# A change to a kernel

A Trainium2 kernel in raw Bass. Each change is traced through the code before it is run; then its result is given, and at the end why.

## The inputs

From the reference program:

~~~python
D_MODEL = 2048
BATCH = 1
SEQ = 256
DEPTH = 1
HEAD_DIM = 128
NSA_HEADS = 8
NSA_KV_GROUPS = 2
NSA_HEADS_PER_GROUP = NSA_HEADS // NSA_KV_GROUPS
NSA_WIDTH = NSA_HEADS * HEAD_DIM
NSA_KV = NSA_KV_GROUPS * HEAD_DIM
NSA_BRANCHES = 3
CMP_BLOCK = 32
CMP_STRIDE = 16
CMP_HIDDEN = 512
SEL_BLOCK = 64
N_SELECT = 16
WINDOW = 512
DIFF_HEADS = 4
DIFF_QK_DIM = 128
DIFF_V_DIM = 2 * DIFF_QK_DIM
DIFF_WIDTH = DIFF_HEADS * DIFF_V_DIM
MIX_WIDTH = NSA_WIDTH + DIFF_WIDTH
IN_SIZES = (NSA_WIDTH,
            NSA_KV, NSA_KV,
            NSA_KV, NSA_KV,
            NSA_KV, NSA_KV,
            NSA_HEADS * NSA_BRANCHES,
            NSA_WIDTH,
            2 * DIFF_HEADS * DIFF_QK_DIM,
            2 * DIFF_HEADS * DIFF_QK_DIM,
            DIFF_WIDTH,
            DIFF_WIDTH)
IN_WIDTH = sum(IN_SIZES)
Q_BLOCK = 128
ROPE_THETA = 10000.0
NORM_EPS = 1e-6
SUBLN_EPS = 1e-5
NEG_INF = -1e30
FORCE_SCORE = 1e9
kernel_name = 'hymba_nsa_diffattn_hybrid'
def setup_inputs(seed: int = 0) -> dict:
    key = jax.random.key(seed)
    ks = jax.random.split(key, 16)
    f32 = jnp.float32
    nrm = lambda k, shape, s: jax.random.normal(k, shape, f32) * s
    return {
        'x': nrm(ks[0], (BATCH, SEQ, D_MODEL), 1.0),
        'norm_w': 1.0 + nrm(ks[1], (DEPTH, D_MODEL), 0.01),
        'w_in': nrm(ks[2], (DEPTH, D_MODEL, IN_WIDTH), D_MODEL ** -0.5),
        'cmp_pos': nrm(ks[3], (DEPTH, CMP_BLOCK, HEAD_DIM), 0.1),
        'cmp_k_w1': nrm(ks[4], (DEPTH, CMP_BLOCK * HEAD_DIM, CMP_HIDDEN), (CMP_BLOCK * HEAD_DIM) ** -0.5),
        'cmp_k_w2': nrm(ks[5], (DEPTH, CMP_HIDDEN, HEAD_DIM), CMP_HIDDEN ** -0.5),
        'cmp_v_w1': nrm(ks[6], (DEPTH, CMP_BLOCK * HEAD_DIM, CMP_HIDDEN), (CMP_BLOCK * HEAD_DIM) ** -0.5),
        'cmp_v_w2': nrm(ks[7], (DEPTH, CMP_HIDDEN, HEAD_DIM), CMP_HIDDEN ** -0.5),
        'lam_q1': nrm(ks[8], (DEPTH, DIFF_QK_DIM), 0.1),
        'lam_k1': nrm(ks[9], (DEPTH, DIFF_QK_DIM), 0.1),
        'lam_q2': nrm(ks[10], (DEPTH, DIFF_QK_DIM), 0.1),
        'lam_k2': nrm(ks[11], (DEPTH, DIFF_QK_DIM), 0.1),
        'subln_w': 1.0 + nrm(ks[12], (DEPTH, DIFF_V_DIM), 0.01),
        'w_out': nrm(ks[13], (DEPTH, MIX_WIDTH, D_MODEL), MIX_WIDTH ** -0.5),
        'final_norm_w': 1.0 + nrm(ks[14], (D_MODEL,), 0.01),
    }
def setup_inputs(seed=0):
    import zlib
    import numpy as np
    out = dict(_drawn_inputs(seed))
    spreads = {}
    factors = {'norm_w': 8.0,
     'cmp_pos': 5.129,
     'lam_q1': 2.807,
     'lam_k1': 3.762,
     'lam_q2': 2.878,
     'subln_w': 8.0,
     'final_norm_w': 5.568}
    for name, (base, spread) in spreads.items():
        noise = np.random.default_rng([zlib.crc32(name.encode()), seed]).standard_normal(out[name].shape)
        drawn = base * np.exp(spread * noise) if base else spread * noise
        out[name] = __import__('jax').numpy.asarray(drawn.astype(out[name].dtype))
    for name, factor in factors.items():
        out[name] = (out[name] * factor).astype(out[name].dtype)
    return out
~~~

## The kernel

This version passes the check below. Parts that the changes do not touch are left out, as marked.

~~~python
from contextlib import ExitStack
import numpy as np
import concourse.bass as bass
from concourse import mybir
P = 128
D_MODEL, SEQ, HEAD = 2048, 256, 128
TT = SEQ // P
KT = D_MODEL // P
CH = 4
NB = 512
CMP_BLOCK, CMP_STRIDE, CMP_HIDDEN = 32, 16, 512
N_CMP = (SEQ - CMP_BLOCK) // CMP_STRIDE + 1
# ... lines 13 to 25 left out
BLOCKS = [("kc", "vc"), ("ks", "kw"), ("vs", "vw"), ("qa", 0), ("qa", 1), ("qb", 0), ("kb", 0), ("qb", 1),
          ("kb", 1), ("vb", 0), ("vb", 1), ("za", 0), ("za", 1), ("zb", 0), ("zb", 1)]
N_IN = len(BLOCKS)
N_OUT = D_MODEL // NB
_in = [("in", b, j) for b in range(N_IN) for j in range(KT // CH)]
_cmp = [(w, 0, j) for w in ("ck", "cv") for j in range(CMP_BLOCK // CH)]
STREAM = [("in", b, j) for b, j in ((0, 0), (1, 0), (0, 1), (1, 1), (0, 2), (0, 3), (1, 2), (1, 3))] + _in[8:9]
for _i in range(0, 16, 2):
    STREAM += _in[9 + max(_i - 1, 0):10 + _i] + _cmp[_i:_i + 2]
STREAM += _in[24:]
STREAM += [("out", n, j) for n in range(N_OUT) for j in range(KT // CH)]
N_CHUNKS = len(STREAM)
LAST = {s[:2]: c for c, s in enumerate(STREAM)}
HALVED = [c for c, s in enumerate(STREAM) if s[0] not in ("ck", "cv")]
PLACE = {c: i for i, c in enumerate(HALVED)}
ROWS = [c for c, s in enumerate(STREAM) if s[0] in ("ck", "cv")]
ROW_PLACE = {c: i for i, c in enumerate(ROWS)}
# ... lines 43 to 61 left out
RAW, SPLIT, ROW_RAW = 4, 3, 2
# ... lines 63 to 71 left out
def program(nc, stream, w_gate, xT, x, norm_w, cmp_pos, ck_w2, cv_w2, lam, subln_w, final_w, consts, out):
    f32, f32r, bf16 = mybir.dt.float32, mybir.dt.float32r, mybir.dt.bfloat16
    ALU, ACT, AX = mybir.AluOpType, mybir.ActivationFunctionType, mybir.AxisListType
    with ExitStack() as ctx:
# ... lines 76 to 83 left out
        r_x = region(4 * TT * D_MODEL)
        x_nat = sb("x_nat", [P, TT, D_MODEL], at=r_x)
        pT_lo = sb("pT_lo", [P, 3, NB], f32r, at=r_x)
        va_lo = sb("va_lo", [P, TT, NB], f32r, at=r_x + 4 * 3 * NB)
        hT = [sb("hT_hi", [P, KT, SEQ], f32r), sb("hT_lo", [P, KT, SEQ], f32r)]
        raw = sb("raw", [P, RAW, CH * NB])
        whi = sb("whi", [P, SPLIT, CH * NB], f32r)
        wlo = sb("wlo", [P, SPLIT, CH * NB], f32r)
# ... lines 92 to 94 left out
        stage = sb("stage", [P, TT, NB], at=r_s)
        stage2 = sb("stage2", [P, TT, NB], at=r_s + 4096)
        sq = sb("sq", [P, D_MODEL], at=r_s)
# ... lines 98 to 102 left out
        nw = sb("nw", [P, KT])
# ... lines 104 to 106 left out
        row_raw = sb("row_raw", [P, ROW_RAW, CH * NB], at=r1)
# ... lines 108 to 118 left out
        fw = sb("fw", [P, D_MODEL], at=r1 + 16384)
        xTs = sb("xTs", [P, KT, SEQ], at=r2)
# ... lines 121 to 126 left out
        mixT = [[sb("mixA_hi", [P, 8, SEQ], f32r, at=r2), sb("mixA_lo", [P, 8, SEQ], f32r, at=r2 + 8192)],
# ... lines 128 to 134 left out
        gwf = sb("gwf", [P, KT, N_GATE], at=r_e)
        gw = sb("gw", [P, KT, 32], at=r_e + 4 * KT * N_GATE)
        pT = sb("pT_hi", [P, 3, NB], f32r, at=r_p)
        junk = sb("junk", [P, 2, NB], at=r_p)
# ... lines 139 to 148 left out
        half = const[:, C_HALF:C_HALF + 4]
# ... lines 150 to 154 left out
        ssy, rsy = small[:, 42:50], small[:, 50:52]
        ssyt, ssyl = small[:, 52:54], small[:, 54:58]
# ... lines 157 to 162 left out
        S = bank("S", 3)
        O = bank("O", 2)
        def acc_bank(n):
            return S[:, 0, :] if n == 3 else acc[n if n < 3 else (n - 4) % 3][:, :]
        def last_use(n):
            return None if n < 4 else n - 4 if n < 7 else n - 3
        def sem(name):
            return ctx.enter_context(nc.semaphore(name))
        raw_in = [sem(f"raw_in{i}") for i in range(RAW)]
        row_in = [sem(f"row_in{i}") for i in range(ROW_RAW)]
        hi_ready, lo_ready = sem("hi_ready"), sem("lo_ready")
        chunk_used = sem("chunk_used")
        xT_in = [sem(f"xT_in{i}") for i in range(len(X_PIECES))]
        w_in = [sem(f"w_in{i}") for i in range(len(W_PIECES))]
        nw_in, warm_ready, x_in, const_in, subw_in, fw_in, w2_in, gw_in, lam_in = (
            sem(n) for n in ("nw_in", "warm_ready", "x_in", "const_in", "subw_in", "fw_in", "w2_in", "gw_in", "lam_in"))
        h_hi, h_lo = sem("h_hi"), sem("h_lo")
        first_hi, first_lo = sem("first_hi"), sem("first_lo")
        x_squared, rstd_steps, tables = sem("x_squared"), sem("rstd_steps"), sem("tables")
        acc_done = sem("acc_done")
        acc_read = {"v": sem("acc_read_v"), "s": sem("acc_read_s")}
        rope_ready = sem("rope_ready")
        kvc_turned, kvc_taken = sem("kvc_turned"), sem("kvc_taken")
        heads_turned, z_turned = sem("heads_turned"), sem("z_turned")
        mask_ready = sem("mask_ready")
        blk_zero, blk_sum = sem("blk_zero"), sem("blk_sum")
        hid_done, hid_taken, hid_turned, hid_act = (sem(n) for n in ("hid_done", "hid_taken", "hid_turned", "hid_act"))
        cmp_out, kcmp_ready, vbd_ready = sem("cmp_out"), sem("kcmp_ready"), sem("vbd_ready")
        gw_ready, g_done, g_taken, g_turned, g_exp = (
            sem(n) for n in ("gw_ready", "g_done", "g_taken", "g_turned", "g_exp"))
        lam_sums, lam_exp = sem("lam_sums"), sem("lam_exp")
        scores_done, max_ready, exp_done, probs_ready = (
            sem(n) for n in ("scores_done", "max_ready", "exp_done", "probs_ready"))
        probs_turned, pT_hi_ready, pT_lo_ready, pv_done, o_taken = (
            sem(n) for n in ("probs_turned", "pT_hi_ready", "pT_lo_ready", "pv_done", "o_taken"))
        cs_done, cs_masked, cs_shift, ce_done, pc_ready, pc_turned, pcT_ready = (
# ... lines 199 to 207 stand in the diff
        def reads(engine, uses):
            return sum(engine in READERS[n // TT] for n in range(uses))
        def values(b, t):
            at = slice(0, NB) if b == 2 else slice((b - 9) * NB, (b - 8) * NB)
            return [m[:, t, at] for m in ((va, va_lo) if b == 2 else (vb, vb_lo))]
        def block_of(c):
            kind, b, _ = STREAM[c]
            return b if kind == "in" else N_IN + b
        def turned(b):
            return SQ // 2 * ROPE.index(b)
        def ends(c):
            return c in LAST.values()
        def wait_used(eng, c):
            if c in (K_END, V_END):
                eng.wait_ge(hid_done, 1 + (STREAM[c][0] == "cv"))
            elif ends(c):
                eng.wait_ge(acc_done, TT * (block_of(c) + 1))
            else:
                eng.wait_ge(chunk_used, sum(not ends(i) for i in range(c + 1)))
        def firsts(c, k):
            return sum(c2 < c or (c2 == c and k2 <= k) for c2, k2, n in W_PIECES if k2 + n < CH)
# ... lines 229 to 233 left out
        def _(sp):
            for i, (c, k, n) in enumerate(W_PIECES):
                if (c, k) in ((0, 0), (2, 0)):
                    x_piece(sp, 0 if c == 0 else 3)
                sp.dma_start(raw[:, c, k * NB:(k + n) * NB], stream[c, :, k * NB:(k + n) * NB]).then_inc(w_in[i], 16)
            x_piece(sp, 4)
            x_piece(sp, 5)
            for c in LOADS:
                if c in ROW_PLACE:
                    m = ROW_PLACE[c]
                    if m >= ROW_RAW:
                        wait_used(sp, ROWS[m - ROW_RAW])
                    sp.dma_start(row_raw[:, m % ROW_RAW, :], stream[c, :, :]).then_inc(row_in[m % ROW_RAW], 16)
                    continue
                n = PLACE[c]
                sp.wait_ge(hi_ready, n - RAW + 1)
                sp.wait_ge(lo_ready, n - RAW + 1)
                if c == RELOAD:
                    sp.wait_ge(pv_done, TT * N_UNITS)
                    sp.dma_start(x_nat[:, :, :], x.rearrange("(t p) d -> p t d", p=P)).then_inc(x_in, 16)
                sp.dma_start(raw[:, n % RAW, :], stream[c, :, :]).then_inc(raw_in[n % RAW], 16)
                if RAW < c <= RAW + TT:
                    t = c - RAW - 1
                    sp.dma_start(x_nat[:, t, :], x[t * P:(t + 1) * P, :]).then_inc(x_in, 16)
            for n in (1, 0, 2, 3):
                if n:
                    sp.wait_ge(y_out_v, n)
# ... lines 261 to 270 stand in the diff
                link.n += 1
                ins.then_inc(pstep, 1)
                pool.wait_ge(pstep, link.n)
            link.n = 0
            pool.memset(const16[:, :], 0.0).then_inc(mask_ready, 1)
            pool.wait_ge(mask_ready, 1)
            pool.affine_select(out=ident16, in_=ident16, compare_op=ALU.not_equal, fill=1.0, base=0,
                               pattern=[[-1, P]], channel_multiplier=1).then_inc(mask_ready, 1)
            pool.affine_select(out=mask16, in_=mask16, compare_op=ALU.is_ge, fill=NEG, base=0,
                               pattern=[[-1, P]], channel_multiplier=1).then_inc(mask_ready, 1)
            for w in ("ck", "cv"):
                pool.memset(blkf[w][:, :, :, N_CMP:NC], 0.0).then_inc(blk_zero, 1)
# ... lines 283 to 285 left out
            link(pool.tensor_scalar(ssq, ssq, 1.0 / D_MODEL, NORM_EPS, ALU.mult, ALU.add))
            pool.tensor_tensor(rstd, ssq, half[:, 0:2], ALU.pow).then_inc(rstd_steps, 1)
            pool.wait_ge(rstd_steps, 1)
            pool.tensor_scalar(nrstd, rstd, -1.0, 0.0, ALU.mult, ALU.add).then_inc(rstd_steps, 1)
            def rope_sum(b):
                w = 2 * HEAD if b == 0 else NB
                for t in range(TT):
                    pool.wait_ge(acc_read["v"], reads("v", TT * b + t + 1))
                    pool.tensor_tensor(stage[:, t, 0:w], stage[:, t, 0:w], stage2[:, t, 0:w], ALU.add)\
                        .then_inc(rope_ready, 1)
            def head_norm(u):
# ... lines 297 to 301 left out
                link(pool.tensor_scalar(rsb, ssb, f / (2 * HEAD), SUBLN_EPS * f, ALU.mult, ALU.add))
                pool.tensor_tensor(rsb, rsb, half, ALU.pow).then_inc(ob_rstd, 1)
# ... lines 304 to 306 left out
                head_norm(u)
            pool.wait_ge(fw_in, 16)
            for n in range(N_OUT - 1):
                for t in range(TT):
                    pool.wait_ge(acc_read["v"], reads("v", TT * (N_IN + n) + t + 1))
                    pool.wait_ge(y_squared, TT * n + t + 1)
                    y = x_nat[:, t, n * NB:(n + 1) * NB]
                    pool.tensor_tensor(y, y, fw[:, n * NB:(n + 1) * NB], ALU.mult).then_inc(yw_ready, 1)
            for t in range(TT):
                pool.wait_ge(y_squared, TT * (N_OUT - 1))
                ss = ssyt[:, t:t + 1]
                link(pool.tensor_scalar(ss, ssy[:, 4 * t:4 * t + 1], 1.0, NORM_EPS, ALU.mult, ALU.add))
# ... lines 319 to 330 stand in the diff
            x_piece(act, 1)
            x_piece(act, 2)
            act.wait_ge(warm_ready, 1)
            act.activation(small[:, 60:61], warm[:, 0:1], ACT.Copy)
            def split_hi(c):
                n = PLACE[c]
                act.wait_ge(raw_in[n % RAW], 16 * (n // RAW))
                wait_used(act, HALVED[n - SPLIT])
                act.activation(whi[:, n % SPLIT, :], raw[:, n % RAW, :], ACT.Copy).then_inc(hi_ready, 1)
            def split_hi_piece(i):
                c, k, n = W_PIECES[i]
                act.wait_ge(w_in[i], 16)
                if c >= SPLIT and k == 0:
                    wait_used(act, c - SPLIT)
                act.activation(whi[:, c % SPLIT, k * NB:(k + n) * NB], raw[:, c, k * NB:(k + n) * NB], ACT.Copy)\
                    .then_inc(hi_ready if k + n == CH else first_hi, 1)
            def h_hi_piece(k):
                act.activation(hT[0][:, k, :], xTs[:, k, :], ACT.Copy, scale=nw[:, k:k + 1]).then_inc(h_hi, 1)
            def x_hi(c, i):
                if c in H_AT:
                    k = CH * H_AT[c] + i
                    for p, (k0, _) in enumerate(X_PIECES):
# ... lines 353 to 355 left out
            def start(c):
                for i in range(CH):
                    x_hi(c, i)
                    for p, (c2, k2, _) in enumerate(W_PIECES):
                        if (c2, k2) == (c, i):
                            split_hi_piece(p)
            def use_done(b, t):
                act.wait_ge(acc_done, TT * b + t + 1)
                return acc_bank(TT * b + t)
            def take_vc():
                for t in range(TT):
                    a = use_done(0, t)
                    act.activation(stage[:, t, NB // 2:NB], a[:, NB // 2:NB], ACT.Copy, scale=rstd[:, t:t + 1])\
                        .then_inc(acc_read["s"], 1)
            def take_v(b, t):
                a = use_done(b, t)
                dst = values(b, t)[0]
                act.activation(dst, a[:, :], ACT.Copy, scale=rstd[:, t:t + 1]).then_inc(acc_read["s"], 1)
            def take_kvc():
                for t in range(TT):
                    act.wait_ge(kvc_turned, t + 1)
                    act.activation(kvcT[:, :, t * P:(t + 1) * P], S[:, 1 + t, :].rearrange("p (h q) -> p h q", h=4), ACT.Copy)\
# ... lines 378 to 393 left out
            def exps(u):
                for t in range(TT):
                    act.wait_ge(max_ready, TT * u + t + 1)
                    for i in range(4):
                        src = S[:, 0, i * P:(i + 1) * P] if t == 0 else \
                            S[:, 1 + i // 2, (i % 2) * SEQ:(i % 2 + 1) * SEQ]
                        act.activation((e0 if t == 0 else e1)[:, i, :], src, ACT.Exp,
                                       bias=nmax[:, 4 * t + i:4 * t + i + 1],
                                       accum_out=sums[:, 4 * t + i:4 * t + i + 1]).then_inc(exp_done, 1)
            def take_pT(u):
# ... lines 404 to 406 left out
                for k in range(3):
                    act.wait_ge(probs_turned, 3 * u + k + 1)
                    act.activation(pT[:, k, 0:w], S[:, k, 0:w], ACT.Copy).then_inc(pT_hi_ready, 1)
# ... lines 410 to 414 left out
            def square_ob(u):
                for t in range(TT):
                    act.wait_ge(pv_done, TT * u + t + 1)
                    for h in range(2):
# ... lines 419 to 422 left out
                        act.activation(junk[:, t, h * SEQ:(h + 1) * SEQ], O[:, t, h * SEQ:(h + 1) * SEQ], ACT.Square,
                                       accum_out=ssb[:, j:j + 1]).then_inc(ob_squared, 1)
            def silu_z(b, t):
                k = b - 11
                a = use_done(b, t)
                if k:
                    act.wait_ge(z_turned, SQ // 2 * k)
                act.activation(stage[:, t, :], a[:, :], ACT.Silu, scale=rstd[:, t:t + 1])\
                    .then_inc(acc_read["s"], 1)
            def mix_hi_part(b):
                k = b - 11
                for t in range(TT):
                    d = mixT[k // 2][0][:, 4 * (k % 2):4 * (k % 2) + 4, t * P:(t + 1) * P]
# ... lines 436 to 438 left out
                    else:
                        act.wait_ge(z_turned, SQ // 2 * (k + 1))
                        src = zT[k][:, :, t * P:(t + 1) * P]
                    act.activation(d, src, ACT.Copy).then_inc(mix_hi, 1)
            def square_y(n, t):
                act.wait_ge(acc_read["v"], reads("v", TT * (N_IN + n) + t + 1))
                if n:
                    act.wait_ge(y_squared, TT * (n - 1) + t + 1)
                else:
                    act.wait_ge(ob_squared, 8)
                act.activation(junk[:, t, :], x_nat[:, t, n * NB:(n + 1) * NB], ACT.Square, scale=D_MODEL ** -0.5,
# ... lines 450 to 461 stand in the diff
            act.dma_start(posT[:, :], cmp_pos).then_inc(const_in, 16)
            start(1)
            def take(c, t):
                for b in (2, 9, 10):
                    if c == LAST["in", b]:
                        take_v(b, t)
                for b in range(11, N_IN):
                    if c == LAST["in", b]:
                        silu_z(b, t)
            for c in range(N_CHUNKS):
                take(c - 1, 1)
# ... lines 473 to 477 left out
                elif c in PLACE and PLACE[c] + 2 < len(HALVED):
                    for i in range(CH):
                        x_hi(c + 2, i)
                    split_hi(HALVED[PLACE[c] + 2])
# ... lines 482 to 489 left out
                if c == 5:
                    act.wait_ge(x_in, 16 * TT)
                    for t in range(TT):
                        if t:
                            act.wait_ge(x_squared, t)
                        act.activation(sq[:, :], x_nat[:, t, :], ACT.Square, accum_out=ssq[:, t:t + 1])\
# ... lines 496 to 502 left out
                if c == GATE_TURN + 1:
                    act.wait_ge(g_turned, 1)
                    for t in range(TT):
                        act.activation(gate[:, t, :], S[:, 1, 32 * t:32 * t + N_GATE], ACT.Exp, scale=nrstd[:, t:t + 1])\
# ... lines 507 to 523 left out
                if c == CMP_SCORES_AT + 5:
                    act.wait_ge(pc_turned, 1)
                    act.activation(pcT[:, :, :], S[:, 0, 0:SEQ].rearrange("p (t q) -> p t q", t=TT), ACT.Copy)\
# ... lines 527 to 540 left out
                if c == UNIT_AT[-1] + 6:
                    act.wait_ge(pv_done, TT * N_UNITS)
                    act.dma_start(fw[:, :], final_w.partition_broadcast(P)).then_inc(fw_in, 16)
                for b in range(11, N_IN):
                    if c == MIX_AT[b]:
                        mix_hi_part(b)
                for n in range(N_OUT - 1):
                    if c == LAST["out", n] + 2:
                        for t in range(TT):
                            square_y(n, t)
                take(c, 0)
            for t in range(TT):
                square_last(t)
# ... lines 554 to 563 stand in the diff
                link.n += 1
                ins.then_inc(vstep, 1)
                dve.wait_ge(vstep, link.n)
            link.n = 0
            dve.memset(warm[:, :], 1.0).then_inc(warm_ready, 1)
            def split_lo(c):
                n = PLACE[c]
                dve.wait_ge(hi_ready, n + 1)
                dve.tensor_tensor(wlo[:, n % SPLIT, :], raw[:, n % RAW, :], whi[:, n % SPLIT, :].bitcast(f32), ALU.subtract)\
                    .then_inc(lo_ready, 1)
            def x_lo(c, i):
                if c in H_AT:
                    k = CH * H_AT[c] + i
                    dve.wait_ge(h_hi, k + 1)
                    dve.scalar_tensor_tensor(hT[1][:, k, :], xTs[:, k, :], nw[:, k:k + 1], hT[0][:, k, :].bitcast(f32),
                                             ALU.mult, ALU.subtract).then_inc(h_lo, 1)
            def start(c):
                for i in range(CH):
                    x_lo(c, i)
                    for c2, k2, n in W_PIECES:
                        if (c2, k2) == (c, i):
                            last = k2 + n == CH
# ... lines 586 to 589 left out
                            at = slice(k2 * NB, (k2 + n) * NB)
                            dve.tensor_tensor(wlo[:, c % SPLIT, at], raw[:, c, at], whi[:, c % SPLIT, at].bitcast(f32),
                                              ALU.subtract).then_inc(lo_ready if last else first_lo, 1)
            def use_done(b, t):
                dve.wait_ge(acc_done, TT * b + t + 1)
                return acc_bank(TT * b + t)
            def rope(b, t):
# ... lines 597 to 599 left out
                a = use_done(b, t)
# ... lines 601 to 611 left out
                dve.scalar_tensor_tensor(stage[:, t, 0:w].rearrange("p (h d) -> p h d", d=HEAD // 2),
                                         a[:, 0:w].rearrange("p (h d) -> p h d", d=HEAD // 2), f, c3, ALU.mult, ALU.mult)
                dve.scalar_tensor_tensor(s4[:, :, 0, :], a4[:, :, 1, :], -f, s3, ALU.mult, ALU.mult)
                dve.scalar_tensor_tensor(s4[:, :, 1, :], a4[:, :, 0, :], f, s3, ALU.mult, ALU.mult)\
                    .then_inc(acc_read["v"], 1)
            def turn(dst, rows, done):
                for i in rows:
                    for j in range(4):
                        src = stage[SQ * i:SQ * (i + 1), :, :].rearrange("p t (h d) -> p t h d", h=4)
                        out = dst[SQ * j:SQ * (j + 1), :, :].rearrange("p h (t q) -> p t h q", t=TT)
                        dve.transpose(out[:, :, :, SQ * i:SQ * (i + 1)], src[:, :, :, SQ * j:SQ * (j + 1)])\
                            .then_inc(done, 1)
# ... lines 624 to 645 left out
            def maxes(u):
                for t in range(TT):
                    dve.wait_ge(scores_done, TT * u + t + 1)
                    dve.wait_ge(mask_ready, 3)
                    src = S[:, 0, :].rearrange("p (m k) -> p m k", m=4) if t == 0 else \
                        S[:, 1:3, :].rearrange("p b (m k) -> p (b m) k", m=2)
                    last = src[:, :, t * P:(t + 1) * P]
                    link(dve.tensor_tensor(last, last, mask16.unsqueeze(1).to_broadcast([P, 4, P]), ALU.add))
                    dve.tensor_reduce(nmax[:, 4 * t:4 * t + 4], src, AX.X, ALU.max, negate=True).then_inc(max_ready, 1)
            def take_v_lo(b, t):
                a = use_done(b, t)
# ... lines 657 to 662 left out
                dve.scalar_tensor_tensor(lo, a[:, :], rstd[:, t:t + 1], hi.bitcast(f32), ALU.mult, ALU.subtract)\
                    .then_inc(acc_read["v"], 1)
            def take_pT_lo(u):
# ... lines 666 to 668 left out
                for k in range(3):
                    dve.wait_ge(pT_hi_ready, 3 * u + k + 1)
                    dve.tensor_tensor(pT_lo[:, k, 0:w], S[:, k, 0:w], pT[:, k, 0:w].bitcast(f32), ALU.subtract)\
                        .then_inc(pT_lo_ready, 1)
            def weights(u):
                g, br = unit_a(u)
                dve.wait_ge(exp_done, 8 * (u + 1))
                link(dve.reciprocal(coef, sums))
                link(dve.tensor_tensor(coef.rearrange("p (t h) -> p t h", t=TT), coef.rearrange("p (t h) -> p t h", t=TT),
                                       gate[:, :, :].rearrange("p t (h b) -> p t h b", b=3)[:, :, 4 * g:4 * g + 4, br],
                                       ALU.mult))
                for t in range(TT):
                    e = e0 if t == 0 else e1
                    for i in range(4):
                        dve.tensor_scalar(e[:, i, :], e[:, i, :], coef[:, 4 * t + i:4 * t + i + 1], None, ALU.mult)\
                            .then_inc(probs_ready, 1)
            def weights_b(u):
                dve.wait_ge(exp_done, 8 * (u + 1))
                link(dve.reciprocal(coef, sums))
                c3 = coef.rearrange("p (t m h) -> p t m h", t=TT, m=2)[:, :, 1, :]
                link(dve.tensor_scalar(c3, c3, nlam, None, ALU.mult))
                for t in range(TT):
                    e = e0 if t == 0 else e1
                    for i in (2, 3):
                        last = dve.tensor_scalar(e[:, i, :], e[:, i, :], coef[:, 4 * t + i:4 * t + i + 1], None, ALU.mult)
                    link(last)
                    for i in range(2):
                        dve.scalar_tensor_tensor(e[:, i, :], e[:, i, :], coef[:, 4 * t + i:4 * t + i + 1], e[:, 2 + i, :],
                                                 ALU.mult, ALU.add).then_inc(probs_ready, 1)
            def take_ob(u):
# ... lines 699 to 701 left out
                for t in range(TT):
                    for h in range(2):
                        j = 2 * t + h
                        dve.scalar_tensor_tensor(ob[:, t, (2 * k + h) * SEQ:(2 * k + h + 1) * SEQ],
                                                 O[:, t, h * SEQ:(h + 1) * SEQ], rsb[:, j:j + 1], subw[:, :],
                                                 ALU.mult, ALU.mult).then_inc(ob_ready, 1)
            def gate_ob(b):
                k = b - 13
                dve.wait_ge(ob_ready, 8)
                for t in range(TT):
                    dve.wait_ge(acc_read["s"], reads("s", TT * b + t + 1))
                    dve.tensor_tensor(stage[:, t, :], stage[:, t, :], ob[:, t, k * NB:(k + 1) * NB], ALU.mult)\
                        .then_inc(zb_ready, 1)
            def mix_a(b):
                k = b - 11
                dve.wait_ge(z_turned, SQ // 2 * (k + 1))
                for t in range(TT):
# ... lines 719 to 721 left out
                    dve.tensor_tensor(stage2[:, t, :].rearrange("p (h q) -> p h q", h=4),
                                      oaT[:, t, 4 * k:4 * k + 4, :], zT[k][:, :, t * P:(t + 1) * P],
                                      ALU.mult).then_inc(mix_f, 1)
            def mix_lo_part(b):
                k = b - 11
                for t in range(TT):
                    hi, lo = (m[:, 4 * (k % 2):4 * (k % 2) + 4, t * P:(t + 1) * P] for m in mixT[k // 2])
# ... lines 729 to 731 left out
            def residual(n, t):
                a = use_done(N_IN + n, t)
                y = x_nat[:, t, n * NB:(n + 1) * NB]
                dve.tensor_tensor(y, a[:, :], y, ALU.add).then_inc(acc_read["v"], 1)
            def take(c, t):
# ... lines 737 to 742 left out
                for n in range(N_OUT - 1):
# ... lines 744 to 747 left out
            for c in range(N_CHUNKS):
# ... lines 749 to 755 left out
                if c == 6:
                    dve.wait_ge(rstd_steps, 2)
                    dve.wait_ge(const_in, 32)
                    for t in range(TT):
                        for tab in (cos, sin):
                            dve.tensor_scalar(tab[:, t, :], tab[:, t, :], rstd[:, t:t + 1], None, ALU.mult)\
# ... lines 762 to 767 left out
                elif c in PLACE and PLACE[c] + 2 < len(HALVED):
                    for i in range(CH):
                        x_lo(c + 2, i)
                    split_lo(HALVED[PLACE[c] + 2])
# ... lines 772 to 775 left out
                for k, w in enumerate(("ck", "cv")):
                    if c == (8, 13)[k]:
# ... lines 778 to 781 left out
                        dve.tensor_tensor(blkf[w][:, :, :, 0:N_CMP], src,
                                          posT[:, :].unsqueeze(2).unsqueeze(3).to_broadcast([P, CMP_BLOCK, 2, N_CMP]),
                                          ALU.add).then_inc(blk_sum, 1)
                if c == 7:
# ... lines 786 to 788 left out
                    dve.tensor_tensor(gw[:, :, 0:N_GATE], gwf[:, :, :], nw[:, :].unsqueeze(2).to_broadcast([P, KT, N_GATE]),
                                      ALU.mult).then_inc(gw_ready, 1)
                if c == 11:
                    dve.wait_ge(lam_in, 16)
                    lv = lamv[:, :, :].rearrange("p (m s) d -> p m s d", m=2)
                    link(dve.tensor_tensor(lamp[:, :, :], lv[:, :, 0, :], lv[:, :, 1, :], ALU.mult))
                    dve.tensor_reduce(lamd, lamp[:, :, :], AX.X, ALU.add).then_inc(lam_sums, 1)
                if c == GATE_TURN + 2:
                    dve.wait_ge(g_exp, TT)
                    link(dve.tensor_scalar(gate[:, :, :], gate[:, :, :], 1.0, None, ALU.add))
                    link(dve.reciprocal(gate[:, :, :], gate[:, :, :]))
                    dve.wait_ge(lam_exp, 1)
                    link(dve.scalar_tensor_tensor(nlam, lamd[:, 1:2], -LAMBDA_INIT, lamd[:, 0:1], ALU.add, ALU.subtract))
                if c == CMP_SCORES_AT + 1:
                    cst = cs[:, :, :, :].rearrange("p t h n -> p (t h) n")
                    dve.wait_ge(cs_done, TT)
                    for t in range(TT):
                        dve.tensor_tensor(cs[:, t, :, :], S[:, 0, t * P:(t + 1) * P].rearrange("p (h n) -> p h n", h=8),
                                          cadd[:, t:t + 1, :].to_broadcast([P, 8, NC]), ALU.add).then_inc(cs_masked, 1)
                    dve.wait_ge(cs_masked, TT)
                    link(dve.tensor_reduce(cstat[:, 0, :], cst[:, :, 0:N_CMP], AX.X, ALU.max))
                    dve.tensor_tensor(cst, cst, cstat[:, 0, :].unsqueeze(2).to_broadcast([P, TT * 8, NC]), ALU.subtract)\
                        .then_inc(cs_shift, 1)
                if c == VALUES_AT + 1:
                    dve.wait_ge(cmp_out, 2)
                    dve.tensor_tensor(vbd[:, :, :], O[:, 0, P:2 * P].unsqueeze(1).to_broadcast([P, 8, P]),
                                      headmask.unsqueeze(2).to_broadcast([P, 8, P]), ALU.mult).then_inc(vbd_ready, 1)
                if c == CMP_SCORES_AT + 3:
                    cet = ce[:, :, :, :].rearrange("p t h n -> p (t h) n")
                    dve.wait_ge(ce_done, 1)
                    link(dve.tensor_reduce(cstat[:, 0, :], cet[:, :, 0:N_CMP], AX.X, ALU.add))
                    link(dve.reciprocal(cstat[:, 1, :], cstat[:, 0, :]))
                    c3 = cstat[:, 1, :].rearrange("p (t h) -> p t h", t=TT)
                    g0 = gate[:, :, :].rearrange("p t (h b) -> p t h b", b=3)[:, :, :, 0]
                    link(dve.tensor_tensor(c3, c3, g0, ALU.mult))
                    for t in range(TT):
                        last = dve.tensor_tensor(ce[:, t, :, :], ce[:, t, :, :], c01[:, t:t + 1, :].to_broadcast([P, 8, NC]),
                                                 ALU.mult)
                    link(last)
                    dve.tensor_tensor(cet, cet, cstat[:, 1, :].unsqueeze(2).to_broadcast([P, TT * 8, NC]), ALU.mult)\
# ... lines 829 to 842 left out
                for b in Z:
                    if c == Z_AT[b] and b < Z[-1]:
                        if b == 13:
                            gate_ob(b)
                        turn_z(b, range(0, 2))
                    if c == Z_AT[b] + 1 and b < Z[-1]:
                        turn_z(b, range(2, 4))
                    if c == MIX_AT[b]:
                        if b < 13:
                            mix_a(b)
                        mix_lo_part(b)
                take(c, 0)
# ... lines 855 to 871 stand in the diff
                for n2 in range(1, N_OUT):
                    y = x_nat[:, t, n2 * NB:(n2 + 1) * NB]
                    yw = y if n2 < n else stage[:, t, :]
                    dve.tensor_scalar(y, yw, rsy[:, t:t + 1], None, ALU.mult).then_inc(y_out_v, 1)
        @block.tensor
        def _(pe):
            shared = {"units": 0, "pT": 0}
            def products(c, tiles=(0, 1)):
                kind, _, j = STREAM[c]
                b = block_of(c)
                if c < 4:
                    return first_products(c)
                s = PLACE[c] % SPLIT
                if c in H_AT:
                    pe.wait_ge(h_hi, CH * (j + 1))
                    pe.wait_ge(h_lo, CH * (j + 1))
                pe.wait_ge(hi_ready, PLACE[c] + 1)
                pe.wait_ge(lo_ready, PLACE[c] + 1)
# ... lines 890 to 892 left out
                for t in tiles:
# ... lines 894 to 897 left out
                    for i in range(CH):
                        k = CH * j + i
                        if kind == "in":
                            xh, xl = (h[:, k, t * P:(t + 1) * P] for h in hT)
                        else:
                            xh, xl = (m[:, k % 8, t * P:(t + 1) * P] for m in mixT[k // 8])
                        wh, wl = whi[:, s, i * NB:(i + 1) * NB], wlo[:, s, i * NB:(i + 1) * NB]
                        pe.matmul(acc_bank(n), xh, wh, start=k == 0, stop=False)
                        pe.matmul(acc_bank(n), xh, wl, start=False, stop=False)
                        last = pe.matmul(acc_bank(n), xl, wh, start=False, stop=k == KT - 1)
                    if k == KT - 1:
# ... lines 909 to 914 stand in the diff
                    k = CH * j + i
                    piece = [(c2, k2, n) for c2, k2, n in W_PIECES if (c2, k2) == (c, i)]
                    wh, wl = (w[:, c % SPLIT, i * NB:(i + 1) * NB] for w in (whi, wlo))
                    xh, xl = ([h[:, k, t * P:(t + 1) * P] for t in range(TT)] for h in hT)
                    pe.wait_ge(h_hi, k + 1)
                    for _, k2, n in piece:
                        pe.wait_ge(hi_ready if k2 + n == CH else first_hi, c + 1 if k2 + n == CH else firsts(c, k2))
                    for t in range(TT):
                        pe.matmul(acc_bank(TT * b + t), xh[t], wh, start=k == 0, stop=False)
                    pe.wait_ge(h_lo, k + 1)
                    for t in range(TT):
                        pe.matmul(acc_bank(TT * b + t), xl[t], wh, start=False, stop=False)
                    for _, k2, n in piece:
                        pe.wait_ge(lo_ready if k2 + n == CH else first_lo, c + 1 if k2 + n == CH else firsts(c, k2))
                    for t in range(TT):
                        last = pe.matmul(acc_bank(TT * b + t), xh[t], wl, start=False, stop=False)
                last.then_inc(chunk_used, 1)
            def products_cmp(c):
                kind, _, j = STREAM[c]
# ... lines 934 to 938 left out
                for i in range(CH):
                    last = pe.matmul(O[32 * i:32 * (i + 1), k, :],
                                     blkf[kind][:, CH * j + i, :, :].rearrange("p g n -> p (g n)"),
                                     row_raw[:, m % ROW_RAW, i * NB:(i + 1) * NB], start=j == 0, stop=j == CMP_BLOCK // CH - 1,
                                     tile_position=(0, 32 * i))
                last.then_inc(hid_done if ends(c) else chunk_used, 1)
            def banks_free():
                if shared["units"]:
                    pe.wait_ge(exp_done, 8 * shared["units"])
                if shared["pT"]:
                    pe.wait_ge(pT_lo_ready, 3 * shared["pT"])
            def turn_kvc():
                pe.wait_ge(const_in, 32)
                for t in range(TT):
                    pe.wait_ge(rope_ready, t + 1)
                    pe.wait_ge(acc_read["s"], t + 1)
                    for h in range(4):
                        last = pe.transpose(S[:, 1 + t, h * P:(h + 1) * P], stage[:, t, h * P:(h + 1) * P], ident)
                    last.then_inc(kvc_turned, 1)
            def gate_products():
                pe.wait_ge(gw_ready, 1)
                for k in range(KT):
                    i = k % 4
                    last = pe.matmul(O[32 * i:32 * (i + 1), 1, 0:SEQ], gw[:, k, :], xTs[:, k, :], start=k < 4,
                                     stop=k >= KT - 4, tile_position=(0, 32 * i))
                last.then_inc(g_done, 1)
            def turn_gates():
                pe.wait_ge(g_taken, 1)
                pe.wait_ge(kvc_taken, TT)
                banks_free()
                for t in range(TT):
                    for i in range(4):
                        last = pe.matmul(S[32 * i:32 * (i + 1), 1, 32 * t:32 * t + N_GATE],
# ... lines 972 to 998 left out
            def cmp_scores(t):
                if t == 0:
                    banks_free()
                    pe.wait_ge(kcmp_ready, 1)
                    pe.wait_ge(heads_turned, turned(4))
                for h in range(8):
                    for i in range(4):
                        last = pe.matmul(S[32 * i:32 * (i + 1), 0, (8 * t + h) * NC:(8 * t + h + 1) * NC],
# ... lines 1007 to 1010 left out
            def turn_cmp():
                banks_free()
                pe.wait_ge(pc_ready, 1)
                for t in range(TT):
                    last = pe.transpose(S[:, 0, t * P:(t + 1) * P], ce[:, t, :, :].rearrange("p h n -> p (h n)"), ident)
                last.then_inc(pc_turned, 1)
            def scores(u):
# ... lines 1018 to 1023 left out
                banks_free()
# ... lines 1025 to 1027 left out
                for t in range(TT):
                    w = (t + 1) * P
                    for i, (q, k) in enumerate(maps):
                        dst = S[:, 0, i * P:(i + 1) * P] if t == 0 else S[:, 1 + i // 2, (i % 2) * SEQ:(i % 2 + 1) * SEQ]
# ... lines 1032 to 1034 left out
            def turn_probs(u):
                a = u < N_A
                banks_free()
# ... lines 1038 to 1042 left out
                for k, (t, kt) in enumerate(((0, 0), (1, 0), (1, 1))):
# ... lines 1044 to 1046 left out
                    for i in range(n):
                        last = pe.transpose(S[:, k, i * P:(i + 1) * P], e[:, i, kt * P:(kt + 1) * P], ident)
                    last.then_inc(probs_turned, 1)
                shared["pT"] = u + 1
            def pv_a(u):
                g, br = unit_a(u)
                first, lastu = u % 2 == 0, u % 2 == 1
# ... lines 1054 to 1058 left out
                for t in range(TT):
                    for kt in range(t + 1):
                        pe.wait_ge(pT_lo_ready, 3 * u + t + kt + 1)
                        vh, vl = (v[:, kt, (2 * (br - 1) + g) * P:(2 * (br - 1) + g + 1) * P] for v in (va, va_lo))
                        pe.matmul(O[:, t, :], vh, pT[:, t + kt, :], start=first and kt == 0, stop=False)
# ... lines 1064 to 1091 left out
            for i in range(WARM_UP):
                pe.matmul(acc_bank(0)[:, 0:P], warm[:, :], warm[:, :], start=True, stop=True)
            for c in range(N_CHUNKS - SPLIT):
                if STREAM[c][0] in ("ck", "cv"):
# ... lines 1096 to 1110 left out
                if c == KEYS_AT:
                    cmp_keys()
                if c == VALUES_AT:
                    cmp_values()
                if c == CMP_SCORES_AT + 4:
                    turn_cmp()
                for u in range(N_UNITS):
                    if c == UNIT_AT[u] + 3:
                        turn_probs(u)
                    if c == UNIT_AT[u] + 4:
                        (pv_a if u < N_A else pv_b)(u)
                for u in range(N_UNITS):
# ... lines 1123 to 1130 stand in the diff
    inv = f(THETA) ** (-np.arange(0, HEAD, 2, dtype=f) / f(HEAD))
    ang = (pos[:, None] * inv[None, :]).astype(f)
    c = np.zeros((P, C_N), f)
    rows = lambda a: a.reshape(TT, P, -1).transpose(1, 0, 2).reshape(P, -1)
    c[:, C_COS:C_COS + 128] = rows(np.cos(ang))
    c[:, C_SIN:C_SIN + 128] = rows(np.sin(ang))
    c[:, C_ID:C_ID + P] = np.eye(P, dtype=f)
    n = np.arange(NC)
    seen = (n * CMP_STRIDE + CMP_BLOCK - 1 <= np.arange(SEQ)[:, None]) & (n < N_CMP)
    c[:, C_CADD:C_CADD + 32] = rows(np.where(seen, 0.0, NEG).astype(f))
    c[:, C_C01:C_C01 + 32] = rows(seen.astype(f))
    c[:, C_SEL:C_SEL + 32] = np.tile(np.eye(32, dtype=f), (4, 1))
# ... lines 1143 to 1145 left out
def kernel(x, norm_w, w_in, cmp_pos, cmp_k_w1, cmp_k_w2, cmp_v_w1, cmp_v_w2, lam_q1, lam_k1, lam_q2, lam_k2,
# ... lines 1147 to 1152 left out
        at, w = COLS[name]
        return w_in[:, at:at + w] if part is None else w_in[:, at + part * NB:at + (part + 1) * NB]
    def chunks(w):
        return w.reshape(-1, CH, P, NB).transpose(0, 2, 1, 3).reshape(-1, P, CH * NB)
    parts = {("in", b): chunks(np.concatenate([cols(s[0]), cols(s[1])], axis=1) if isinstance(s[1], str) else cols(*s))
             for b, s in enumerate(BLOCKS)}
    parts["ck", 0], parts["cv", 0] = chunks(a(cmp_k_w1)[0]), chunks(a(cmp_v_w1)[0])
    parts.update({("out", n): chunks(w_out[:, n * NB:(n + 1) * NB]) for n in range(N_OUT)})
    tiles = lambda w: a(w.reshape(-1, P, w.shape[-1]).transpose(1, 0, 2))
    arrays = {
        "stream": a(np.stack([parts[k, b][j] for k, b, j in STREAM])),
# ... lines 1164 to 1166 left out
        "norm_w_t": a(a(norm_w)[0].reshape(KT, P).T),
# ... lines 1168 to 1177 left out
    res = nc.dram_tensor("result", (SEQ, D_MODEL), mybir.dt.float32, kind="ExternalOutput").ap()
    program(nc, *args, res)
    r = run_bass_kernel_spmd(nc, [arrays], core_ids=[0])
    return r.results[0]["result"].reshape(1, SEQ, D_MODEL)
~~~

## The check

Each version is built for the chip and then run in the instruction-level simulator with its race detector on. The run must end, and the outputs must be finite and agree with the reference within bounds. A version can fail by a data race, a semaphore race, a deadlock, NaN or inf, wrong values, a read of memory that it has not written, or a refusal by the build. The simulator fills memory that was never written with NaN and refuses most reads of bytes that still belong to an earlier tile.

## Change 1, to the kernel above

~~~diff
--- before.py
+++ after.py
@@ -199,9 +199,9 @@
             sem(n) for n in ("cs_done", "cs_masked", "cs_shift", "ce_done", "pc_ready", "pc_turned", "pcT_ready"))
         ob_squared, ob_rstd, ob_ready = (sem(n) for n in ("ob_squared", "ob_rstd", "ob_ready"))
         zb_ready, mix_f, mix_hi, mix_lo = (sem(n) for n in ("zb_ready", "mix_f", "mix_hi", "mix_lo"))
-        y_squared, yw_ready, y_rstd, y_out_s, y_out_v = (
-            sem(n) for n in ("y_squared", "yw_ready", "y_rstd", "y_out_s", "y_out_v"))
-        y_half, yw_last = sem("y_half"), sem("yw_last")
+        y_squared, yw_ready, y_sum, y_rstd, y_out_s, y_out_v = (
+            sem(n) for n in ("y_squared", "yw_ready", "y_sum", "y_rstd", "y_out_s", "y_out_v"))
+        y_half, y_last, yw_last, half_done = (sem(n) for n in ("y_half", "y_last", "yw_last", "half_done"))
         stored, vstep, pstep = sem("stored"), sem("vstep"), sem("pstep")
         READERS = {b: "v" for b in range(N_IN + N_OUT)}
         READERS.update({0: "vs", 2: "sv", 9: "sv", 10: "sv", 11: "s", 12: "s", 13: "s", 14: "s"})
@@ -261,10 +261,10 @@
                 else:
                     sp.wait_ge(y_out_s, 1)
                 sp.dma_start(out[0:P, n * NB:(n + 1) * NB], x_nat[:, 0, n * NB:(n + 1) * NB]).then_inc(stored, 16)
-            for n in (1, 2):
-                sp.wait_ge(y_out_v, N_OUT - 1 + n)
-                sp.dma_start(out[P:2 * P, n * NB:(n + 1) * NB], x_nat[:, 1, n * NB:(n + 1) * NB]).then_inc(stored, 16)
-            sp.wait_ge(stored, 16 * TT * N_OUT)
+            sp.wait_ge(y_out_v, N_OUT)
+            sp.wait_ge(y_out_s, TT)
+            sp.dma_start(out[P:2 * P, 0:2 * NB], x_nat[:, 1, 0:2 * NB]).then_inc(stored, 16)
+            sp.wait_ge(stored, 16 * (N_OUT + 2))
         @block.gpsimd
         def _(pool):
             def link(ins):
@@ -319,12 +319,10 @@
                 for n in range(1, N_OUT - 1):
                     link(pool.tensor_tensor(ss, ss, ssy[:, 4 * t + n:4 * t + n + 1], ALU.add))
             for t in range(TT):
-                ss = ssyt[:, t:t + 1]
-                pool.wait_ge(y_squared, TT * (N_OUT - 1) + 2 * t + 1)
-                link(pool.tensor_tensor(ss, ss, ssyl[:, 2 * t:2 * t + 1], ALU.add))
-                pool.wait_ge(y_squared, TT * (N_OUT - 1) + 2 * t + 2)
-                link(pool.tensor_scalar(ss, ssyl[:, 2 * t + 1:2 * t + 2], 1.0, ss, ALU.mult, ALU.add))
-                pool.tensor_tensor(rsy[:, t:t + 1], ss, half[:, 0:1], ALU.pow).then_inc(y_rstd, 1)
+                pool.wait_ge(y_squared, TT * (N_OUT - 1) + t + 1)
+                pool.tensor_tensor(ssyt[:, t:t + 1], ssyt[:, t:t + 1], ssyl[:, 2 * t:2 * t + 1], ALU.add).then_inc(y_sum, 1)
+                pool.wait_ge(y_last, t + 1)
+                pool.tensor_tensor(rsy[:, t:t + 1], ssyl[:, 2 * t + 1:2 * t + 2], half[:, 0:1], ALU.pow).then_inc(y_rstd, 1)
         @block.scalar
         def _(act):
             act.dma_start(nw[:, :], norm_w).then_inc(nw_in, 16)
@@ -450,12 +448,10 @@
                                accum_out=ssy[:, 4 * t + n:4 * t + n + 1]).then_inc(y_squared, 1)
             def square_last(t):
                 n, w = N_OUT - 1, NB // 2
-                act.wait_ge(y_squared, TT * n + 2 * t)
-                for h in range(2):
-                    at = slice(n * NB + h * w, n * NB + (h + 1) * w)
-                    act.wait_ge(y_half, 2 * t + h + 1)
-                    act.activation(junk[:, t, h * w:(h + 1) * w], x_nat[:, t, at], ACT.Square, scale=D_MODEL ** -0.5,
-                                   accum_out=ssyl[:, 2 * t + h:2 * t + h + 1]).then_inc(y_squared, 1)
+                act.wait_ge(y_squared, TT * n + t)
+                act.wait_ge(y_half, 2 * t + 1)
+                act.activation(junk[:, t, 0:w], x_nat[:, t, n * NB:n * NB + w], ACT.Square, scale=D_MODEL ** -0.5,
+                               accum_out=ssyl[:, 2 * t:2 * t + 1]).then_inc(y_squared, 1)
             act.wait_ge(nw_in, 16)
             start(0)
             act.dma_start(const[:, :], consts).then_inc(const_in, 16)
@@ -554,10 +550,8 @@
                 act.wait_ge(y_rstd, t + 1)
                 act.wait_ge(yw_ready, TT * (N_OUT - 2) + t + 1)
                 act.activation(x_nat[:, t, 0:NB], x_nat[:, t, 0:NB], ACT.Copy, scale=rsy[:, t:t + 1]).then_inc(y_out_s, 1)
-            act.wait_ge(y_out_s, TT)
-            act.dma_start(out[P:2 * P, 0:NB], x_nat[:, 1, 0:NB]).then_inc(stored, 16)
             act.wait_ge(y_out_v, TT * (N_OUT - 1))
-            act.dma_start(out[P:2 * P, 3 * NB:], x_nat[:, 1, 3 * NB:]).then_inc(stored, 16)
+            act.dma_start(out[P:2 * P, 2 * NB:], x_nat[:, 1, 2 * NB:]).then_inc(stored, 16)
         @block.vector
         def _(dve):
             def link(ins):
@@ -855,17 +849,27 @@
             n = N_OUT - 1
             dve.wait_ge(fw_in, 16)
             for t in range(TT):
-                a = use_done(N_IN + n, t)
+                a = acc_bank(TT * (N_IN + n) + t)
+                y = x_nat[:, t, n * NB:(n + 1) * NB]
+                if t:
+                    dve.wait_ge(half_done, 1)
+                else:
+                    use_done(N_IN + n, t)
                 for h in range(2):
                     at = slice(h * NB // 2, (h + 1) * NB // 2)
-                    y = x_nat[:, t, n * NB + h * NB // 2:n * NB + (h + 1) * NB // 2]
-                    dve.tensor_tensor(y, a[:, at], y, ALU.add).then_inc(y_half, 1)
-                dve.wait_ge(y_half, 2 * (t + 1))
+                    dve.tensor_tensor(y[:, at], a[:, at], y[:, at], ALU.add).then_inc(y_half, 1)
+                if t:
+                    dve.wait_ge(y_half, 2 * (t + 1))
+                    use_done(N_IN + n, t)
+                    dve.tensor_tensor(y[:, NB // 2:], S[:, 0, 0:NB // 2], y[:, NB // 2:], ALU.add).then_inc(y_half, 1)
+                dve.wait_ge(y_half, 2 * (t + 1) + t)
+                dve.wait_ge(y_sum, t + 1)
+                dve.wait_ge(y_squared, TT * n + t + 1)
+                dve.tensor_tensor_reduce(junk[:, t, NB // 2:], y[:, NB // 2:], y[:, NB // 2:], 1.0 / D_MODEL, ssyt[:, t:t + 1],
+                                         ALU.mult, ALU.add, ssyl[:, 2 * t + 1:2 * t + 2]).then_inc(y_last, 1)
                 if t == 0:
                     dve.wait_ge(z_turned, SQ // 2 * len(Z))
-                dve.tensor_tensor(stage[:, t, :], x_nat[:, t, n * NB:(n + 1) * NB], fw[:, n * NB:(n + 1) * NB], ALU.mult)\
-                    .then_inc(yw_last, 1)
-                dve.wait_ge(y_squared, TT * n + 2 * (t + 1))
+                dve.tensor_tensor(stage[:, t, :], y, fw[:, n * NB:(n + 1) * NB], ALU.mult).then_inc(yw_last, 1)
                 dve.wait_ge(yw_ready, TT * (N_OUT - 2) + t + 1)
                 dve.wait_ge(yw_last, t + 1)
                 dve.wait_ge(y_rstd, t + 1)
@@ -909,6 +913,20 @@
                         last.then_inc(acc_done, 1)
                     elif t == tiles[-1]:
                         last.then_inc(chunk_used, 1)
+            def last_products(c, t):
+                n, s = TT * block_of(c) + t, PLACE[c] % SPLIT
+                banks_free()
+                for h, (to, first, done) in enumerate(((acc_bank(n)[:, 0:NB // 2], False, half_done),
+                                                       (S[:, 0, 0:NB // 2], True, acc_done))):
+                    at = slice(h * NB // 2, (h + 1) * NB // 2)
+                    for i in range(CH):
+                        k = CH * STREAM[c][2] + i
+                        xh, xl = (m[:, k % 8, t * P:(t + 1) * P] for m in mixT[k // 8])
+                        wh, wl = (w[:, s, i * NB:(i + 1) * NB][:, at] for w in (whi, wlo))
+                        pe.matmul(to, xh, wh, start=first and i == 0, stop=False)
+                        pe.matmul(to, xh, wl, start=False, stop=False)
+                        last = pe.matmul(to, xl, wh, start=False, stop=k == KT - 1)
+                    last.then_inc(done, 1)
             def first_products(c):
                 _, b, j = STREAM[c]
                 for i in range(CH):
@@ -1123,8 +1141,9 @@
                     if c == UNIT_AT[u]:
                         scores(u)
             for t in range(TT):
-                for c in range(N_CHUNKS - SPLIT, N_CHUNKS):
+                for c in range(N_CHUNKS - SPLIT, N_CHUNKS - t):
                     products(c, (t,))
+            last_products(N_CHUNKS - 1, 1)
 def _tables():
     f = np.float32
     pos = np.arange(SEQ, dtype=f)
~~~

### Trace

1. Hunks in order.
   - Semaphores: `y_sum`, `y_last`, `half_done` are added.
   - SP tail: two row-tile-1 stores become one of columns 0:1024, and the final count becomes `16 * (N_OUT + 2)`.
   - Pool tail: one add into `ssyt`, then the power reads `ssyl[:, 2t+1]`.
   - `square_last`: one half only, writing `junk[:, t, 0:256]` and `ssyl[:, 2t]`.
   - ACT stores: two become one, columns 1024:2048.
   - DVE tail: `half_done`, a third add from `S[:, 0, 0:256]`, and `tensor_tensor_reduce` into `junk[:, t, 256:]` and `ssyl[:, 2t+1]`.
   - PE: `last_products` writes an accumulator half and S bank 0; the last loop is one chunk shorter for t=1.

2. PE chunks. N_IN=15, N_OUT=4, so the last block is 18. `range(N_CHUNKS - SPLIT, N_CHUNKS - t)` gives three chunks for t=0 and two for t=1. The third chunk of t=1 goes to `last_products(N_CHUNKS - 1, 1)`, with n=37 and k=12..15. Are its operands ready, given that it waits on no `hi_ready` or mix semaphore? `products(N_CHUNKS - 1, (0,))` ran earlier on PE and waited for `hi_ready` and `lo_ready` at `PLACE[c] + 1`. It read the same `whi`/`wlo` slot. Its matmuls read the same `mixT[1]` groups 4..7 at columns of t=0. The mix waits at lines 890 to 892 are left out, but they precede the `for t in tiles` loop and so do not depend on the tile. Nothing reloads that slot after the last chunk. Closed.

3. Sums. `acc_bank(37)` is `acc[(37-4)%3]` = `acc[0]`; tile 0 (n=36) is `acc[2]`. Columns 0:256 take k=12..15 with `start=False`, so they add to k=0..11. Columns 256:512 keep k=0..11. The first matmul into S bank 0 has `first and i == 0`, which starts fresh, and that bank collects k=12..15 for the upper columns. All three products (hi·hi, hi·lo, lo·hi) appear for each k. DVE adds `a[:, at]` for both halves and then `S[:, 0, 0:NB // 2]` to the upper half. No term is missing or doubled.

4. Does the start in S bank 0 clear bits of a live group? The Trainium skill's PSUM page says the clear covers the whole 2 KiB bank on the written quadrants. Only S bank 0 is touched; S is used as an accumulator only for n=3. The accumulator bank is not cleared. Its upper columns never get a `stop`, but the same page says `last_mm` has no observable effect and allows a synchronised read of a partial sum. Closed as to the chip's rule.

5. Is S bank 0 free? `banks_free()` waits for `exp_done` at 8 times the units and `pT_lo_ready` at 3 times the transposed units. The last `turn_probs` sets `shared["pT"] = u + 1`. `take_pT_lo` waits on `pT_hi_ready` before each read, so both ACT's and DVE's last reads are done at that count. Earlier uses of the bank, such as `turn_cmp`, precede those units' rewrites. Closed by `pT_lo_ready`.

6. Bank conflict: on `half_done` DVE reads all of `acc[0]` while PE continues. PE's remaining matmuls target only S bank 0. MATMULs complete in program order, so the increment on the last lower-half matmul covers every earlier write to `acc[0]`. DVE reads S only after `use_done(18, 1)`, which is `acc_done` ≥ 38. The increment to 37 comes from tile 0's last chunk and the increment to 38 from the second pass of `last_products`. Closed.

7. `y_half`. t=0: increments 1 and 2, then the wait is `2*1+0` = 2. t=1: 3 and 4, wait 4, third add makes 5, wait `2*2+1` = 5. ACT waits `2t+1`: 1 and 3, each the lower-half add. At 3 ACT reads columns 0:256 of the block, while the third add touches only 256:512. The DVE wait at 2 stands before increment 3, so the count cannot be met by other increments. Closed.

8. Reduction. `y_sum` ≥ t+1 orders pool's `ssyt[:, t]` write before DVE reads it as the starting scalar. That value holds three block sums, `NORM_EPS` and the lower half. Pool's earlier writes to it pass through `link`, so its own read is ordered. The product is scaled by `1.0 / D_MODEL`, which equals the square of ACT's `D_MODEL ** -0.5`. The result, `ssyl[:, 2t+1]`, is then the full mean square plus eps, and `y_last` precedes pool's power. Adjacent columns of `ssyl` are separate bytes. The operands are SBUF fp32 and the argument order (scale, scalar, two ops, accumulator output) is consistent with use; the Trainium skill does not give the builder's signature, which leaves a small risk.

9. `junk` conflict? `square_y(2, t)` writes the full `junk[:, t, :]`. DVE waits `y_squared` ≥ 7 for t=0 and 8 for t=1. ACT's increments 1..6 precede the 7th because `square_last(0)` itself waits for 6. Thus every full-width ACT write is done before DVE's upper-half write. In t=1, ACT writes only 0:256 of the row. The alias with `pT` is ordered by `pv_done`, through ACT's `square_ob`, to the same count. Closed by `dve.wait_ge(y_squared, TT * n + t + 1)`.

10. Does the removed second `y_squared` wait leave ACT reading x_nat while DVE rewrites it? The final scale writes block 3 after `y_rstd`, and DVE has already waited for count 7 or 8, which is the only ACT read of that block. DVE's own reduce read is finished by `y_last`, which `y_rstd` requires. `stage` still waits for `z_turned`. The third add has one PSUM input, which is legal.

11. Deadlock trip. DVE t=0: adds, then waits y_sum 1. ACT `square_last(0)` makes `y_squared` 7; pool makes `y_sum` 1; DVE reduces, `y_last` 1; pool makes `y_rstd` 1; DVE scales. `yw_ready` ≥ 5 comes from pool's earlier loops. DVE t=1 waits `half_done`, which PE gives without DVE. ACT is at `square_last(1)` and needs only `y_half` 3; pool needs `y_squared` 8 and then `y_last` 2. No wait points backward; PE's `banks_free` counts were reached long before. Closed.

12. Stores. `y_out_v` 1..3 are row-tile 0, 4 is block 1 of tile 1, 6 is the last. SP stores blocks 0 and 1 after `y_out_v` ≥ 4 and `y_out_s` ≥ 2; ACT stores blocks 2 and 3 after `TT * (N_OUT - 1)` = 6. Six DMAs give 96 = 16*(4+2). All columns of tile 1 are covered once. Closed.

13. Weighing. No fault was met. The riskiest new access is PE writing S bank 0 next to DVE's read of the half-finished accumulator; separate banks, `half_done` and `acc_done` close it. What remains uncertain is the new reduce instruction's handling of a pointer starting value and the unstopped upper half. The forecast is a pass.

Verdict before the run: it passes the check (chance of passing: 86 in 100).

### Result

The version passed the check.

## Why change 1 passed

A near version deadlocked:

~~~text
DeadlockException: Deadlock detected!
simulate(): machine quiescent with 13 timeline(s) still parked — deadlock:
  Core 0: ACT waits for PL, PL waits for ACT.
  Core 0: ACT is stuck at I-999 (EventSemaphore, just before kernel.py:553): y_rstd (Sem192) is 0 and must be >= 1. PL I-488 (TensorTensor, kernel.py:326) would add 1, but comes 1 instruction after I-486, where PL is stuck; 1 more instruction would add to it.
  Core 0: PL is stuck at I-486 (TensorTensor, kernel.py:323): y_squared (Sem189) is 7 and must be >= 8. ACT I-1003 (Activation, kernel.py:454) would add 1, but comes 3 instructions after I-999, where ACT is stuck.
[cut]
~~~

From that version to this one (the hunks that bear on the fault; 3 others are left out):

~~~diff
--- before.py
+++ after.py
@@ -322,5 +322,4 @@
                 pool.wait_ge(y_squared, TT * (N_OUT - 1) + t + 1)
                 pool.tensor_tensor(ssyt[:, t:t + 1], ssyt[:, t:t + 1], ssyl[:, 2 * t:2 * t + 1], ALU.add).then_inc(y_sum, 1)
-            for t in range(TT):
                 pool.wait_ge(y_last, t + 1)
                 pool.tensor_tensor(rsy[:, t:t + 1], ssyl[:, 2 * t + 1:2 * t + 2], half[:, 0:1], ALU.pow).then_inc(y_rstd, 1)
~~~

The likeliest break was a cycle between ACT and Pool over the two row tiles. One ACT loop runs `square_last(t)`, then `act.wait_ge(y_rstd, t + 1)` and the scaling of block 0, for each `t`. ACT's eighth `y_squared` increment, from `square_last(1)`, therefore comes after its wait for `y_rstd` 1.

In this version one Pool loop body holds the `y_squared` wait, the `y_sum` add, `pool.wait_ge(y_last, t + 1)` and the power that increments `y_rstd`. Tile 0 reaches `y_rstd` 1 needing only `y_squared` 7 and `y_last` 1, which DVE supplies after `y_sum` 1.

The near version had a second `for t in range(TT):` before the `y_last` wait. Pool first tried to finish both `y_sum` adds. The message shows this: PL I-486 needs `y_squared` 8 and finds 7, the power I-488 stands behind it, and ACT I-999 waits for `y_rstd` 1, with I-1003, the increment to 8, behind that. Removing that one line opens the cycle. The deciding rule comes from the code and the message: each engine's waits stand in its own program order, and a wait must not stand ahead of the increment that its supplier needs. The pass is the simulator's; no chip run is shown.

The trace in hindsight. The forecast was right. Step 11 decided it, though incompletely: its order "pool makes `y_rstd` 1" before tile 1 is what avoids the deadlock.

Step 11 is incomplete at "needs only `y_half` 3": that holds once ACT is at `square_last(1)`, but the step does not say how ACT gets there. Before `square_last(1)` ACT also waits for `y_rstd` 1 and `yw_ready` 5, and inside it for `y_squared` 7. That `y_rstd` wait is the link that deadlocked the near version.

Step 2 rests on left-out mix waits, and step 5's "precede those units' rewrites" on schedule constants not printed. The pass settles, for this build and simulator, step 8's doubt about the reduce's arguments and starting scalar, and step 4's unstopped upper half.

To carry over. When a reduction over row tiles is split among engines, write out each engine's full per-tile order of waits and increments. Check that no engine waits for tile 1's count before it gives the tile 0 result that the supplier of that count waits for.
